# A change to a kernel

A Trainium2 kernel in raw Bass. Each change is traced through the code before it is run; then its result is given, and at the end why.

## The inputs

From the reference program:

~~~python
D_MODEL = 1024
BATCH = 1
SEQ = 1024
DEPTH = 1
GRID_W = 64
CTX_LEN = 256
MIX_W = D_MODEL
GDN_W = MIX_W // 2
GDN_DK = 128
GDN_DV = 128
GDN_HEADS = GDN_W // GDN_DV
SSM_W = MIX_W - GDN_W
SSM_HEADDIM = 64
SSM_HEADS = SSM_W // SSM_HEADDIM
SSM_GROUPS = 2
SSM_STATE = 128
SHORT_CONV = 3
CHUNK = 64
D_FF = ((8 * D_MODEL // 3 + 127) // 128) * 128
FFN_CONV = 3
EPS = 1e-6
GDN_SPLITS = (GDN_HEADS * GDN_DK, GDN_HEADS * GDN_DK, GDN_HEADS * GDN_DV, GDN_W, 2 * GDN_HEADS, 2 * GDN_HEADS)
SSM_SPLITS = (SSM_W, SSM_W, SSM_GROUPS * SSM_STATE, SSM_GROUPS * SSM_STATE, 2 * SSM_HEADS)
IN_DIM = sum(GDN_SPLITS) + sum(SSM_SPLITS)
GDN_CONV_CH = 2 * GDN_HEADS * GDN_DK + GDN_HEADS * GDN_DV
SSM_CONV_CH = SSM_W + 2 * SSM_GROUPS * SSM_STATE
D_RNN = 1024
RNN_BLOCKS = 8
RNN_BLOCK_W = D_RNN // RNN_BLOCKS
CONV_W = 4
LRU_C = 8.0
N_HEADS = 8
QK_NOPE = 128
QK_ROPE = 64
QK_DIM = QK_NOPE + QK_ROPE
V_DIM = 128
Q_LORA = 256
KV_LORA = 256
ROPE_THETA = 10000.0
Q_BLOCK = 128
def setup_inputs(seed=0):
    out = dict(first_inputs(seed))
    for name, value in second_inputs(seed + 1).items():
        if name != "x":
            out[name + "_2"] = value
    return out
def setup_inputs(seed=0):
    import zlib
    import numpy as np
    out = dict(_drawn_inputs(seed))
    spreads = {}
    factors = {'ctx': 3.374,
     'c_ctx': 3.836,
     'gdn_norm_g': 2.763,
     'ssm_conv_b': 3.003,
     'ssm_norm_g': 2.704,
     'ffn_conv_b': 3.46,
     'lru_ba_2': 64.0,
     'lru_bx_2': 38.251,
     'q_norm_g_2': 4.246,
     'kv_norm_g_2': 2.754,
     'qk_norm_q_g_2': 4.05,
     'qk_norm_k_g_2': 4.253,
     'router_bg_2': 18.594,
     'router_be_2': 15.554,
     'conv_b_2': 4.267}
    for name, (base, spread) in spreads.items():
        noise = np.random.default_rng([zlib.crc32(name.encode()), seed]).standard_normal(out[name].shape)
        drawn = base * np.exp(spread * noise) if base else spread * noise
        out[name] = jnp.asarray(drawn.astype(out[name].dtype))
    for name, factor in factors.items():
        out[name] = (out[name] * factor).astype(out[name].dtype)
    return out
~~~

## The kernel

This version passes the check below. Parts that the changes do not touch are left out, as marked.

~~~python
import numpy as np
from contextlib import ExitStack, contextmanager
import concourse.bass as bass
from concourse import mybir
from concourse.alu_op_type import AluOpType as ALU
F32 = mybir.dt.float32
I32 = mybir.dt.int32
U32 = mybir.dt.uint32
ACT = mybir.ActivationFunctionType
AX = mybir.AxisListType
P = 128
BANK = 512
D = 1024
KT = D // P
SEQ, CTX = 1024, 256
NX, NC = SEQ // P, CTX // P
NT = NX + NC
T = SEQ + CTX
# ... lines 19 to 26 left out
FT = DFF // P
GRID = 64
NH, NOPE, ROPE, DV = 8, 128, 64, 128
QK = NOPE + ROPE
LORA = 256
LT = LORA // P
# ... lines 33 to 71 left out
STAGE_NUMBERS = iter(range(1 << 30))
@contextmanager
def stage(nc, *names):
    number = next(STAGE_NUMBERS)
    sems = [nc.alloc_semaphore(f"{n}_s{number}") for n in names]
# ... lines 77 to 81 left out
    at = first
# ... lines 83 to 97 left out
def front(nc, S, io, x_stage, h, high, low, pj):
    GROUP, N_W, N_U, FIRST = BANK, 3, 3, 4
    with ExitStack() as ctx, stage(
# ... lines 101 to 103 left out
        rows_in, w_in = sems[:NT], sems[NT:NT + N_W]
# ... lines 105 to 247 left out
SLOTS = NT + NC
# ... lines 249 to 273 left out
        self.ws, self.ws_high, self.ws_low = [tile(f"ws_{n}", 32) for n in ("raw", "high", "low")]
        self.raw, self.high, self.low = [tile(f"first_{n}", P) for n in ("raw", "high", "low")]
def projections(nc, S, io, tri, high, low, pj):
    tiles = projection_tiles()
    MODS, M0 = 4 * KT, 2 * KT
    N, RING = len(tiles), 4
# ... lines 280 to 282 left out
    turned = [m for m, t in enumerate(tiles) if t.turns]
    stored = [m for m, t in enumerate(tiles) if t.feat is not None]
    convs = [m for m, t in enumerate(tiles) if t.conv is not None]
    with ExitStack() as ctx, stage(
# ... lines 287 to 290 left out
        w_in = sems[0:2]
        high_taken, w_split = sems[2:4]
        chunk_done, free = sems[4:7], sems[7:10]
        (convolved, activated, squared, summed, norms_taken, rooted, turn_done, turn_free) = sems[10:18]
        feat_out, tok_out = sems[18:22], sems[22:24]
        small_turned, small_taken, gates_in, act_done, gates_done, cols_full, cols_taken, cols_exp, rows_turned, rows_taken, record_done, gates_out, zeroed, mod_in0, mod_in1, c_in, c_ready, mod_used, chain = sems[24:]
# ... lines 297 to 300 left out
        parts = [(pj.high, pj.low), (tile("w_high1", [P, KT, P]), tile("w_low1", [P, KT, P]))]
# ... lines 302 to 304 left out
        raw, con = tile("raw", [P, 2, W2]), tile("con", [P, 2, W2])
        act_t = [tile(f"act{b}", [P, T]) for b in range(RING)]
        sq = tile("sq", [P, T])
# ... lines 308 to 685 left out
        self.S, self.H = tile(f"S{d}", GW), tile(f"H{d}", GW)
# ... lines 687 to 691 left out
def recurrences(nc, S, acc):
    names = DIRECTION_SEMS
    with ExitStack() as ctx, stage(nc, *[f"{n}_{d}" for d in range(2) for n in names], "chain", "zeroed",
                                *GATE_SEMS) as sems:
        sem = [DirectionSems(sems[d * len(names):(d + 1) * len(names)]) for d in range(2)]
        chain, zeroed = sems[2 * len(names):2 * len(names) + 2]
# ... lines 698 to 755 left out
        with nc.Block() as block:
# ... lines 757 to 969 left out
            def _(act):
# ... lines 971 to 978 left out
                def raw(s, d):
# ... lines 980 to 1314 left out
def rounded(ap):
    return ap.bitcast(mybir.dt.float32r)
def feature_tiles(w_dram):
    return w_dram.rearrange("(k p) m -> p k m", p=P)
class Source:
    def __init__(self, high, x, low):
        self.high, self.x, self.low = high, x, low
# ... lines 1322 to 1330 left out
def mix_out(nc, S, io, acc, mix, h, w_first, ff_parts, xT, spare, stream, ps_ff):
    FIRST = SEQ // (2 * P)
    with ExitStack() as ctx, stage(nc, "in0", "in1", "w_in0", "w_in1", "w_high_done", "w_split", "x_weighted", "y_gated", "o_gated", "summed",
# ... lines 1334 to 1341 left out
        loaded, w_in = [in0, in1], [w_in0, w_in1]
        tile = lambda n, shape: ctx.enter_context(nc.sbuf_tensor(n, shape, F32))
        w = w_first + [(tile(f"w_out_high{m}", [P, KT, P]), tile(f"w_out_low{m}", [P, KT, P])) for m in range(2, KT)]
        raw = [spare[:, 2 + b, :].rearrange("p (k c) -> p k c", c=P) for b in range(2)]
# ... lines 1346 to 1355 left out
        sq, y_rows = sqr, [y_row, acc_sq]
# ... lines 1357 to 1650 left out
IN2_X, IN2_Y, IN2_CQ, IN2_PE, IN2_GA, IN2_GB = 0, 1024, 2048, 2560, 2624, 3648
# ... lines 1652 to 1661 left out
def feed_forward(nc, S, io, parts, h, hidden, gu, xT, u, spare, stream, ps, tables, w_head, place):
    GATED, sets = 2 * FT, 4
    PARTS = [(0, 8), (8, 7), (15, 7)]
    N = GATED + len(PARTS) * KT
# ... lines 1666 to 1678 left out
    with ExitStack() as ctx, stage(nc, "w_in0", "w_in1", "high_taken", "w_split", "tile_done", "free0", "free1", "free2", "free3", "convolved", "activated", "zeroed", "slot_read", "hid_high", "hid_low", "x_in",
# ... lines 1680 to 1687 left out
        w_in, free = [w_in0, w_in1], [free0, free1, free2, free3]
# ... lines 1689 to 1691 left out
        raw = [as_weights(spare[:, 1 + b, :]) for b in range(2)]
# ... lines 1693 to 1702 left out
        lat, sq = spare, place
# ... lines 1704 to 1710 left out
        with nc.Block() as block:
            @block.sync
            def _(sp):
                for t in range(2, TOTAL):
                    if t >= 4:
                        sp.wait_ge(w_split, t - 3)
                    view, n = weights(t)
                    sp.dma_start(raw_of(t)[:, 0:n, :], view).then_inc(w_in[t % 2], 16)
                    if t == GATED:
                        sp.wait_ge(tile_done, GATED)
                        sp.dma_start(xT[:, :, :], stream).then_inc(x_in, 16)
                    if t == N + 2:
                        sp.wait_ge(tile_done, N)
                        sp.dma_start(ints, io["positions"][0, :].partition_broadcast(P)).then_inc(pos_in, 16)
                        sp.dma_start(w_head[:, :, :, :], io["w_head"][0]).then_inc(head_in, 16)
                sp.wait_ge(head_in, 16)
            @block.gpsimd
            def _(pool):
# ... lines 1729 to 1735 left out
                for t in range(2, TOTAL):
                    high, low = parts[t % 2]
                    n = weights(t)[1]
                    pool.wait_ge(w_in[t % 2], 16 * (t // 2))
                    pool.wait_ge(tile_done, t - 1)
                    nc.gpsimd.tensor_copy(rounded(high[:, 0:n, :]), raw_of(t)[:, 0:n, :]).then_inc(high_taken, 1)
                    pool.wait_ge(high_taken, t - 1)
                    nc.gpsimd.tensor_tensor(rounded(low[:, 0:n, :]), raw_of(t)[:, 0:n, :], high[:, 0:n, :], ALU.subtract).then_inc(w_split, 1)
                    if NORM + 3 <= t < NORM + 2 + KT:
                        collect(t - NORM - 2)
                pool.wait_ge(lat_squared, LT + 1)
                nc.gpsimd.tensor_tensor(sq[:, 1, :], sq[:, 1, :], sq[:, 2, :], ALU.add).then_inc(keys_joined, 1)
            @block.tensor
            def _(pe):
# ... lines 1750 to 1756 left out
                for t in range(N):
# ... lines 1758 to 1761 left out
                    if t >= 2:
                        pe.wait_ge(w_split, t - 1)
# ... lines 1764 to 1777 left out
                    last.then_inc(tile_done, 1)
                def token_sums():
                    wait_taken(pe, N - 1)
# ... lines 1781 to 1784 left out
                    last.then_inc(summed, 1)
# ... lines 1786 to 1790 left out
                def factor_spread():
                    pe.wait_ge(scaled, 1)
                    wait_taken(pe, N - 2)
# ... lines 1794 to 1809 left out
                def query_sums(m):
                    pe.wait_ge(lat_squared, LT + 2 + m)
# ... lines 1812 to 1819 left out
                for i in range(UN):
                    pe.wait_ge(w_split, N + i - 1)
                    if i < 2:
                        wait_taken(pe, N + i - sets)
# ... lines 1824 to 1840 left out
                    last.then_inc(tile_done, 1)
# ... lines 1842 to 1851 left out
            def _(act):
                def slots(part):
                    first, n = PARTS[part]
                    for k in range(n):
# ... lines 1856 to 1859 left out
                        else:
                            act.wait_ge(tile_done, LAST[part] + 1)
                        nc.scalar.activation(rounded(hidden.high[:, k, :]), gu[:, first + k, :], ACT.Copy).then_inc(hid_high, 1)
                act.wait_ge(zeroed, 1)
                for f in range(FT + 1):
# ... lines 1865 to 1867 left out
                    if f < FT:
                        act.wait_ge(tile_done, 2 * f + 1)
# ... lines 1870 to 1881 left out
                for m in range(KT):
                    wait_taken(act, NORM + m)
                    act.dma_start(stream[:, m, :], xT[:, m, :]).then_inc(x_out[m], 16)
                    if m >= 2:
                        act.wait_ge(collected, 2 * (m - 2) if m > 2 else 2)
                    nc.scalar.activation(squares[2 * (m % 2)], xT[:, m, :], ACT.Square).then_inc(squared, 1)
                    nc.scalar.activation(squares[2 * (m % 2) + 1], xT[:, m, :], ACT.Square, scale=S.vec[:, fg + m:fg + m + 1]).then_inc(squared, 1)
                    u_part(m)
                def latent(i):
                    act.wait_ge(tile_done, N + i + 1)
                    rows, out = ROPE if i == 0 else P, lat_ps[i % 2]
                    nc.scalar.activation(halves(sq[0:rows, i, :]), out[0:rows, :, :], ACT.Square).then_inc(lat_squared, 1)
# ... lines 1894 to 1906 left out
                nc.scalar.activation(rot[:, :], ang, ACT.Sin).then_inc(turned, 1)
# ... lines 1908 to 1913 left out
            def _(dve):
                link = Chain(dve, chain)
                ts, tt, stt = nc.vector.tensor_scalar, nc.vector.tensor_tensor, nc.vector.scalar_tensor_tensor
                def low(part):
                    first, n = PARTS[part]
                    for k in range(n):
                        dve.wait_ge(hid_high, slots_before[part] + k + 1)
                        tt(rounded(hidden.low[:, first + k, :]), gu[:, first + k, :], hidden.high[:, k, :], ALU.subtract).then_inc(hid_low, 1)
                nc.vector.memset(grid[:, :, :], 0.0).then_inc(zeroed, 1)
                for f in range(FT):
# ... lines 1924 to 1938 left out
                    dve.wait_ge(tile_done, 2 * f + 2)
# ... lines 1940 to 1943 left out
                def u_low_part(m):
                    dve.wait_ge(u_high, m + 1)
                    tt(rounded(u.low[:, m, :]), u.x[:, m, :], u.high[:, m, :], ALU.subtract).then_inc(u_low, 1)
                for t in range(GATED, N):
# ... lines 1948 to 1950 left out
                    dve.wait_ge(tile_done, t + 1)
# ... lines 1952 to 1955 left out
                    if t >= NORM:
                        wait_taken(dve, t)
                        ts(u.x[:, m, :], xT[:, m, :], both[:, m:m + 1], None, ALU.mult).then_inc(u_formed, 1)
# ... lines 1959 to 1967 left out
                dve.wait_ge(summed, 1)
                ts(den[:, 0, :], SUMS[:, 0:NX], 1.0 / D, EPS, ALU.mult, ALU.add)
                ts(st[:, 0, :], SUMS[:, 0:NX], 1.0 / D, EPS, ALU.mult, ALU.add).then_inc(mean_done, 1)
# ... lines 1971 to 1975 left out
                ts(st[:, 1, :], st[:, 1, :], 1.0 / D, EPS, ALU.mult, ALU.add).then_inc(mean_done, 1)
# ... lines 1977 to 1994 left out
                dve.wait_ge(turned, 1)
# ... lines 1996 to 2007 left out
                dve.wait_ge(lat_free, LT + 1)
                for m in range(LT):
                    tt(halves(lat[:, m, :]), halves(lat[:, m, :]), SPREAD[:, :, :], ALU.mult)
                dve.wait_ge(q_summed, LT)
                link(stt(den[:, 2, :], SUMS[:, 2 * NX:3 * NX], 1.0 / LORA, den[:, 0, :], ALU.mult, ALU.add))
                link(stt(den[:, 2, :], SUMS[:, 3 * NX:4 * NX], 1.0 / LORA, den[:, 2, :], ALU.mult, ALU.add))
                ts(tok[:, 0:NX], den[:, 2, :], EPS, None, ALU.mult)
HEAD_UNITS = [("k", 0), ("k", 1), ("q", 0), ("q", 1), ("q_rope", 0), ("q_rope", 1), ("keys", 0), ("keys", 1), ("v", 0), ("v", 1)]
UNITS_AT = {0: (0, 1), 1: (2, 3), 2: (4, 5), 3: (6, 7), 4: (8,), 5: (9,)}
SUMS_AT = {3: 0, 4: 4}
# ... lines 2018 to 2023 stand in the diff
    rot, kr, tok = tables.rot, tables.kr, tables.tok
# ... lines 2025 to 2044 stand in the diff
        tr, po, pj = bank("tr", 2), bank("po"), [bank(f"pj{b}") for b in range(2)]
        q_n, q_r, k_n, k_r = [lambda h, i=i: qk[:, h % 2, i, :] for i in range(4)]
        half = lambda c: slice(c * BANK, (c + 1) * BANK)
        with nc.Block() as block:
            @block.sync
            def _(sp):
                for h in range(1, NH):
# ... lines 2052 to 2057 stand in the diff
                    kind, c = HEAD_UNITS[j]
                    n = UPH * h + j
                    out, W = pj[n % 2], weights_of(h)
                    if j == 0 and h:
                        pe.wait_ge(w_in[h % 2], 16 * ((h + 1) // 2))
                    if n >= 2:
                        pe.wait_ge(free[n % 2], n // 2)
                    if kind in ("q", "q_rope", "k"):
                        i, first = {"q": (0, LT), "q_rope": (1, LT), "k": (2, 0)}[kind]
                        for m in range(LT):
                            last = nc.tensor.matmul(out[:, :], W[:, m, i, :], lat[:, first + m, half(c)], start=(m == 0), stop=(m == LT - 1))
                    elif kind == "v":
                        for t in range(4):
                            for m in range(LT):
                                at = (4 * c + t) * P
                                last = nc.tensor.matmul(out[:, t * P:(t + 1) * P], lat[:, m, at:at + P], W[:, m, 3, :],
# ... lines 2074 to 2077 left out
                    last.then_inc(unit_done, 1)
                def sums(h, first):
# ... lines 2080 to 2082 left out
                    if first:
                        last.then_inc(summed, 1)
                def scores(u):
# ... lines 2086 to 2089 left out
                    if u >= 2:
                        pe.wait_ge(exp_done, u - 1)
# ... lines 2092 to 2096 left out
                    if u == 0:
                        pe.wait_ge(mask_ready, 1)
                    nc.tensor.matmul(sc[u % 2][:, q_cols], rounded(one[:, :]), rounded(mask[:, :]), start=False, stop=True).then_inc(scores_done, 1)
                def turn(u):
                    pe.wait_ge(probs_done, u + 1)
                    if u >= 1:
                        pe.wait_ge(turned_out, u)
                    for t in range(units[u][1] + 1):
                        last = nc.tensor.transpose(tr[:, t * P:(t + 1) * P], p[u % 2][:, t * P:(t + 1) * P], S.ident)
                    last.then_inc(turned, 1)
                def values(u):
                    h, b = units[u]
                    pe.wait_ge(turned_out, u + 1)
                    if u >= 1:
                        pe.wait_ge(o_copied, u)
                    for t in range(b + 1):
                        last = nc.tensor.matmul(po[:, 0:P], v[h % 2][:, t, :], pT[u % 2][:, t * P:(t + 1) * P], start=(t == 0), stop=(t == b))
                    last.then_inc(pv_done, 1)
# ... lines 2115 to 2123 left out
                for u in range(U + 1):
# ... lines 2125 to 2128 left out
                    if following:
                        for j in UNITS_AT.get(at, ()):
                            head_unit(h + 1, j)
                        if at in SUMS_AT:
                            pe.wait_ge(o_copied, u - 1)
# ... lines 2134 to 2141 left out
            def _(act):
                def head_unit(h, j):
# ... lines 2144 to 2146 left out
                    if kind in ("q", "k"):
                        i, to, g = {"q": (0, q_n, "q_g_nope"), "k": (2, k_n, "k_g_nope")}[kind]
                        act.wait_ge(unit_done, n + 1)
# ... lines 2150 to 2157 left out
                    elif kind == "q_rope":
                        act.wait_ge(unit_done, n + 1)
                        nc.scalar.activation(sq[0:ROPE, 1, half(c)], src[0:ROPE, :], ACT.Square).then_inc(rope_squared, 1)
# ... lines 2161 to 2163 left out
                def root(h):
# ... lines 2165 to 2167 left out
                    nc.scalar.activation(sq[:, 2, :], sq[:, 2, :], ACT.Sqrt, scale=1.0 / QK).then_inc(rooted, 1)
                    act.wait_ge(sums_taken, h + 1)
                    nc.scalar.activation(norm[:, h % 2, :], norm[:, h % 2, :], ACT.Sqrt).then_inc(rooted, 1)
                def exponential(u):
                    h, b = units[u]
                    n = (b + 1) * P
                    act.wait_ge(max_done, u + 1)
                    if u >= 2:
                        act.wait_ge(turned, u - 1)
                    nc.scalar.activation(p[u % 2][:, 0:n], sc[u % 2][:, 0:n], ACT.Exp, bias=st[:, u % 2, 1:2],
                                         scale=norm[:, h % 2, b:b + 1], accum_out=st[:, u % 2, 2:3]).then_inc(exp_done, 1)
# ... lines 2179 to 2182 left out
                for u in range(U):
# ... lines 2184 to 2186 left out
                    for j in UNITS_AT.get(u % NX, ()) if h + 1 < NH else ():
                        head_unit(h + 1, j)
                    if u % NX == ROOT_AT and h + 1 < NH:
                        root(h + 1)
                    n = (b + 1) * P
                    act.wait_ge(turned, u + 1)
                    if u >= 2:
                        act.wait_ge(pv_done, u - 1)
                    nc.scalar.activation(pT[u % 2][:, 0:n], tr[:, 0:n], ACT.Copy).then_inc(turned_out, 1)
            @block.gpsimd
            def _(pool):
# ... lines 2198 to 2203 stand in the diff
                ts, tt, stt = nc.vector.tensor_scalar, nc.vector.tensor_tensor, nc.vector.scalar_tensor_tensor
                nc.vector.tensor_copy(rounded(one[:, :]), S.ident)
                nc.vector.tensor_copy(rounded(mask[:, :]), S.mat[:, MAT["neg1"], :]).then_inc(mask_ready, 1)
                def head_unit(h, j):
                    kind, c = HEAD_UNITS[j]
                    n = UPH * h + j
# ... lines 2210 to 2214 left out
                    elif kind == "v":
                        dve.wait_ge(unit_done, n + 1)
                        nc.vector.tensor_copy(v[h % 2][:, 4 * c:4 * c + 4, :].rearrange("p t c -> p (t c)"), src[:, :]).then_inc(done, 1)
                    elif kind == "keys":
                        dve.wait_ge(unit_done, n + 1)
                        tt(sq[:, 2, half(c)], src[:, :], tok_row[:, half(c)], ALU.add).then_inc(done, 1)
                def take_sums(h):
                    dve.wait_ge(summed, h + 1)
# ... lines 2223 to 2227 left out
                def divide_rotary(h):
                    tt(k_r(h), kr[:, :], sq[:, 2, :], ALU.mult).then_inc(head_ready, 1)
# ... lines 2230 to 2233 left out
                def maximum(u):
# ... lines 2235 to 2237 left out
                    stt(st[:, u % 2, 1:2], st[:, u % 2, 0:1], -1.0, norm[:, h % 2, b:b + 1], ALU.mult, ALU.mult).then_inc(max_done, 1)
# ... lines 2239 to 2248 left out
                for u in range(U + 1):
                    if u < U:
                        h, b = units[u]
                        n = (b + 1) * P
                        dve.wait_ge(exp_done, u + 1)
                        link(nc.vector.reciprocal(st[:, u % 2, 3:4], st[:, u % 2, 2:3]))
                        nc.vector.tensor_scalar(p[u % 2][:, 0:n], p[u % 2][:, 0:n], st[:, u % 2, 3:4], None, ALU.mult).then_inc(probs_done, 1)
                    if u + 1 < U:
                        maximum(u + 1)
                    if u % NX == 4 and u < U and h + 1 < NH:
                        take_sums(h + 1)
                    if u >= 1:
                        w_h, w_b = units[u - 1]
                        dve.wait_ge(pv_done, u)
                        nc.vector.tensor_copy(oT[:, w_h, w_b * P:(w_b + 1) * P], po[:, 0:P]).then_inc(o_copied, 1)
                    if u < U and h + 1 < NH:
                        for j in UNITS_AT.get(u % NX, ()):
                            head_unit(h + 1, j)
                        if u % NX == 5:
                            inverse(h + 1)
# ... lines 2269 to 2275 stand in the diff
    LAST_GATE = R + 2 * KT - 2
    def weights(t):
        if t < X:
            m, view = t // 2, (w_in2[:, :, IN2_GB:IN2_GB + D], feature_tiles(io["w_mla_o_2"]))[t % 2]
        elif t < Y:
            m, view = t - X, w_in2[:, :, IN2_X:IN2_X + D]
        elif t < R:
            m, view = t - Y, w_in2[:, :, IN2_Y:IN2_Y + D]
        elif t < W:
            m, view = (t - R) // 2, (w_in2[:, :, IN2_GA:IN2_GA + D], feature_tiles(io["w_rnn_o_2"]))[t % 2]
        else:
            m, view = t - W, feature_tiles(io["w_out_2"])
        return view[:, :, m * P:(m + 1) * P]
    def source(t):
        if t >= W:
            return merged_parts
        if t < X and t % 2:
            return o
        return xr_parts if R <= t and t % 2 else u
    with ExitStack() as ctx, stage(nc, "w_in0", "w_in1", "high_taken", "w_split", "tile_done", "free0", "free1", "o_high_done", "o_low_done",
                                   "lru_loaded", "lam_ready", "lam_exp", "lam_done", "gates_full",
                                   "sig_done", "exps_done", "mult_ready", "rooted", "scanned", "multiplied", "xr_high_done",
                                   "xr_low_done", "merged_done", "m_high_done", "m_low_done", "x_in", "spread", "router_in", "gw_ready",
                                   "x_done", "x_squared", "collected", "router_done", "expert_in", "half_done", "factor_in", "scaled", "gated", "chain") as (
            w_in0, w_in1, high_taken, w_split, tile_done, free0, free1, o_high_done, o_low_done, lru_loaded,
            lam_ready, lam_exp, lam_done, gates_full, sig_done, exps_done, mult_ready, rooted, scanned, multiplied, xr_high_done,
            xr_low_done, merged_done, m_high_done, m_low_done, x_in, spread, router_in, gw_ready, x_done, x_squared, collected, router_done, expert_in, half_done, factor_in, scaled, gated, chain):
# ... lines 2303 to 2310 stand in the diff
        ps = [ctx.enter_context(nc.psum_tensor(f"ps_br{b}", [P, 2, BANK], F32)) for b in range(2)]
        ps_lru = ctx.enter_context(nc.psum_tensor("ps_lru", [P, 2, 2 * BANK], F32))
        r, g, a, e2 = [lambda b, i=i: temps[:, 4 * b + i, :] for i in range(4)]
        row = [spare[:, 0, :], spare[:, 3, :]]
        squares, acc_sq = [temps[:, KT - 2 + b, :] for b in range(2)], xr[:, KT - 2, :]
        logits = ps_lru[:, 1, :].rearrange("p (n c) -> p n c", c=P)[:, :, 0:NG + NE]
# ... lines 2317 to 2319 left out
        whole = lambda ap: ap.rearrange("p a c -> p (a c)")
        lam0, ba, bx = VEC["lru_lambda_2"][0], VEC["lru_ba_2"][0], VEC["lru_bx_2"][0]
        cw, cb = VEC["conv_w_2"][0], VEC["conv_b_2"][0]
        lam = S.vec[:, lam0:lam0 + KT]
        flat = lambda n: lam_t[n][:, :]
# ... lines 2325 to 2333 stand in the diff
                    if t == X + 1:
                        wait_taken(sp, X - 1)
                        for j, n in enumerate(("lru_wa_2", "lru_wx_2")):
                            sp.dma_start(w_lru[j], io[n].rearrange("n k j -> k n j")).then_inc(lru_loaded, 16)
                    if t == W:
                        sp.wait_ge(tile_done, LAST_GATE + 1)
                        sp.dma_start(xT[:, :, :], stream).then_inc(x_in, 16)
                    if t == W + 1:
                        sp.wait_ge(tile_done, W)
                        sp.dma_start(first_experts[0][:, :], io["exp_w"][0:P, :]).then_inc(expert_in, 16)
                        sp.dma_start(routing[:, :], io["routing"]).then_inc(expert_in, 16)
                    if t == W + 3:
                        sp.dma_start(first_experts[1][:, :], io["exp_w"][STATIC * P:(STATIC + 1) * P, :]).then_inc(expert_in, 16)
                sp.wait_ge(expert_in, 48)
            @block.gpsimd
            def _(pool):
                def collect(m):
                    pool.wait_ge(x_squared, m + 1)
# ... lines 2352 to 2364 stand in the diff
                collect(KT - 2)
            @block.tensor
            def _(pe):
                def gates(n):
                    wait_taken(pe, X + n)
# ... lines 2370 to 2373 left out
                    for j in range(2):
                        for c in range(2):
                            last = nc.tensor.matmul(ps_lru[:, j, c * BANK:(c + 1) * BANK], w_lru[j][:, n, :],
                                                    xr[:, n, c * BANK:(c + 1) * BANK], start=True, stop=True)
                    last.then_inc(gates_full, 1)
                def sums(sq, tiles):
# ... lines 2380 to 2383 left out
                def router(m, tiles):
                    for n in tiles:
                        nc.tensor.matmul(logits[:, n, :], xT[:, m, n * P:(n + 1) * P], gw[:, m, :],
# ... lines 2387 to 2395 left out
                low_done = {G + 1: o_low_done, R + 1: xr_low_done, W: m_low_done}
                for t in range(N):
                    if t == W - 1:
                        pe.wait_ge(sig_done, KT)
                        for n in range(NX):
# ... lines 2401 to 2408 stand in the diff
                    def part(c, k, j):
                        w, x = factors[j]
                        return nc.tensor.matmul(ps[t % 2][:, c, :], rounded(w[:, k, :]), rounded(x[:, k, c * BANK:(c + 1) * BANK]),
                                                start=(k == 0 and j == 0), stop=(k == KT - 1 and j == 2))
                    if t < N - 1:
# ... lines 2414 to 2427 left out
                    last.then_inc(tile_done, 1)
# ... lines 2429 to 2440 left out
            def _(act):
# ... lines 2442 to 2459 left out
                def xr_high(m):
                    act.wait_ge(multiplied, m + 1)
                    nc.scalar.activation(rounded(xr_parts.high[:, m, :]), xr[:, m, :], ACT.Copy).then_inc(xr_high_done, 1)
# ... lines 2463 to 2465 left out
                nc.scalar.activation(factor[:, :], tables.factor[:, :], ACT.Copy).then_inc(factor_in, 1)
# ... lines 2467 to 2480 left out
                act.wait_ge(tile_done, LAST_GATE + 1)
                for m in range(KT):
                    act.wait_ge(merged_done, m + 1)
                    nc.scalar.activation(rounded(merged_parts.high[:, m, :]), merged[:, m, :], ACT.Copy).then_inc(m_high_done, 1)
                for m in range(KT - 1):
# ... lines 2486 to 2488 left out
                    nc.scalar.activation(acc_sq if m == 0 else squares[m % 2], xT[:, m, :], ACT.Square).then_inc(x_squared, 1)
                act.wait_ge(collected, KT - 3)
                for c in range(2):
                    at = slice(c * BANK, (c + 1) * BANK)
                    act.wait_ge(x_done, KT + c)
                    nc.scalar.activation(squares[(KT - 1) % 2][:, at], xT[:, KT - 1, at], ACT.Square).then_inc(x_squared, 1)
                nc.scalar.activation(flat("e")[:, 0:1], S.ones[:, 0:1], ACT.Sqrt)
            @block.vector
            def _(dve):
                tt, stt, ts = nc.vector.tensor_tensor, nc.vector.scalar_tensor_tensor, nc.vector.tensor_scalar
                link = Chain(dve, chain)
                def scale(t, to):
                    dve.wait_ge(tile_done, t + 1)
# ... lines 2502 to 2504 left out
                def convolve(m):
                    dve.wait_ge(tile_done, X + m + 1)
# ... lines 2507 to 2515 left out
                def unit(n):
# ... lines 2517 to 2523 left out
                    nc.vector.tensor_tensor_scan(xr[:, n, :], a(b), g(b), 0.0, ALU.mult, ALU.add).then_inc(scanned, 1)
                link(ts(flat("m"), lam, -1.0, 0.0, ALU.mult, ALU.max))
                stt(flat("e"), flat("m"), -2.0, lam, ALU.mult, ALU.subtract).then_inc(lam_ready, 1)
# ... lines 2527 to 2534 left out
                tt(gw[:, :, :], gw[:, :, :], over(S.vec[:, g0:g0 + KT], [P, KT, NG + NE]), ALU.mult).then_inc(gw_ready, 1)
                low_parts(nc, dve, o, o_high_done, o_low_done)
                dve.wait_ge(factor_in, 1)
                for m in range(KT):
                    scale(G + 2 * m, row[m % 2])
                    dve.wait_ge(gated, m + 1)
                    dve.wait_ge(tile_done, G + 2 * m + 2)
                    tt(halves(merged[:, m, :]), halves(row[m % 2]), ps[1][:, :, :], ALU.mult).then_inc(free[1], 1)
# ... lines 2543 to 2547 left out
                for m in range(KT):
# ... lines 2549 to 2551 left out
                    tt(xr[:, m, :], xr[:, m, :], row[m % 2], ALU.mult).then_inc(multiplied, 1)
                    if m >= 1:
                        dve.wait_ge(xr_high_done, m)
                        tt(rounded(xr_parts.low[:, m - 1, :]), xr[:, m - 1, :], xr_parts.high[:, m - 1, :], ALU.subtract).then_inc(xr_low_done, 1)
                dve.wait_ge(xr_high_done, KT)
                tt(rounded(xr_parts.low[:, KT - 1, :]), xr[:, KT - 1, :], xr_parts.high[:, KT - 1, :], ALU.subtract).then_inc(xr_low_done, 1)
                def merged_low(m):
                    dve.wait_ge(m_high_done, m + 1)
                    tt(rounded(merged_parts.low[:, m, :]), merged[:, m, :], merged_parts.high[:, m, :], ALU.subtract).then_inc(m_low_done, 1)
                for m in range(KT):
# ... lines 2562 to 2566 left out
                    dve.wait_ge(tile_done, R + 2 * m + 2)
                    tt(halves(row[m % 2]), halves(row[m % 2]), ps[1][:, :, :], ALU.mult).then_inc(free[1], 1)
                    wait_taken(dve, R + 2 * m + 1)
                    tt(merged[:, m, :], merged[:, m, :], row[m % 2], ALU.add).then_inc(merged_done, 1)
# ... lines 2571 to 2574 left out
                for m in range(KT):
                    link(stt(xT[:, m, :], xT[:, m, :], S.vec[:, fg + m:fg + m + 1], ps_lru[:, 0, :], ALU.mult, ALU.mult))
                    if m == KT - 1:
                        for c in range(2):
# ... lines 2579 to 2581 left out
                            else:
                                dve.wait_ge(tile_done, N)
                            tt(xT[:, m, at], xT[:, m, at], ps[m % 2][:, c, :], ALU.add).then_inc(x_done, 1)
                        break
                    dve.wait_ge(tile_done, W + m + 1)
# ... lines 2587 to 2606 left out
def experts(nc, S, io, xT, spare, w, routing, offset):
# ... lines 2608 to 2615 left out
    with ExitStack() as ctx, stage(
            nc, *[f"w13_in{n}" for n in range(6)], *[f"w2_in{n}" for n in range(6)], *[f"late_in{n}" for n in range(3)],
            *[f"x_in{n}" for n in range(3)], "y_out0", "y_out1", *[f"h_stored{t}" for t in range(NX)],
            *[f"tile_in{t}" for t in range(NX)], "turned", "rooted", "inverted", "scaled", "h_ready", "diff_ready", "exp_done", "counted", "chain", "hot_ready", "blocks_ready", "marks_ready", "spots_ready",
            "root_split", "shares_ready", "shares_done", "share_ready", "rounded_ready", "u_chain", "placed", "chosen", "ranked", "table_done", "tok_found", "tok_spread", "tok_ready", "table_ready", "over_ready", "over_done", "over_share_ready", "over_found", "over_spread", "over_tok_ready", "weights_ready", "x_taken",
            "xT_ready", "h_done", "s_ready", "g_ready", "g_turned", "gT_ready", "y_done", "y_ready", "added", "out_stored") as sems:
        w13_in, w2_in, late_in, x_in, y_out = sems[0:6], sems[6:12], sems[12:15], sems[15:18], sems[18:20]
        h_stored, tile_in = sems[20:28], sems[28:36]
        (turned, rooted, inverted, scaled, h_ready, diff_ready, exp_done, counted, chain, hot_ready, blocks_ready, marks_ready, spots_ready,
         root_split, shares_ready, shares_done, share_ready, rounded_ready, u_chain, placed, chosen, ranked, table_done, tok_found, tok_spread, tok_ready, table_ready, over_ready, over_done, over_share_ready, over_found, over_spread, over_tok_ready, weights_ready, x_taken,
         xT_ready, h_done, s_ready, g_ready, g_turned, gT_ready, y_done, y_ready, added, out_stored) = sems[36:]
        at = lambda n, shape, where, dt=F32: nc.alloc_sbuf_tensor_at(f"mo_{n}", shape, dt, offset=where)
        low, middle, top_place = offset["oT"] + UNIT * 4, offset["uT"] + 2 * UNIT * 4, offset["o_high"] + UNIT * 4
# ... lines 2629 to 2661 left out
        rank, whole, past, first, high = [tile(n, [P, 2 * NX]) for n in ("rank", "whole", "past", "first", "high")]
# ... lines 2663 to 2700 left out
        with nc.Block() as block:
            @block.sync
            def _(sp):
# ... lines 2704 to 2719 left out
                sp.wait_ge(turned, NX)
# ... lines 2721 to 2738 left out
                for t in range(NX):
                    for n in range(2):
                        sp.dma_start(y_back(t)[:, n * D:(n + 1) * D],
                                     S.y_dram[n * SEQ + t * P:n * SEQ + (t + 1) * P, :]).then_inc(tile_in[t], 16)
# ... lines 2743 to 2747 left out
            def _(pool):
                gtt, gts = nc.gpsimd.tensor_tensor, nc.gpsimd.tensor_scalar
                link = Chain(pool, u_chain)
                nc.gpsimd.tensor_copy(rounded(under_tri[:, :]), S.mat[:, MAT["before"], :]).then_inc(rounded_ready, 1)
# ... lines 2752 to 2782 left out
                def gather(b):
                    n = rank_of(b)
                    for c in range(QUARTERS):
                        rows = over_tok[:, c, n:n + 1] if is_late(b) else tok[:, c, n:n + 1]
                        nc.gpsimd.indirect_dma_start(
                            out=x[b % 3][:, c * SEGMENT:(c + 1) * SEGMENT], out_offset=None, in_=h_quarters, in_offset=bass.IndirectOffsetOnAxis(
                                ap=rows, axis=0), bounds_check=QUARTERS * SEQ - 1, oob_is_err=False).then_inc(x_in[b % 3], 16)
                def scatter(b):
                    n = rank_of(b)
                    rows = over_table[:, n:n + 1] if is_late(b) else table[:, n:n + 1]
                    nc.gpsimd.indirect_dma_start(
                        out=S.y_dram, out_offset=bass.IndirectOffsetOnAxis(ap=rows, axis=0), in_=y[b % 2],
                        in_offset=None, bounds_check=2 * SEQ - 1, oob_is_err=False).then_inc(y_out[b % 2], 16)
# ... lines 2796 to 2814 left out
            def _(pe):
# ... lines 2816 to 2826 left out
                for t in range(NX):
# ... lines 2828 to 2833 left out
                    last.then_inc(turned, 1)
# ... lines 2835 to 2899 left out
            def _(act):
                nc.scalar.activation(rinv[:, :], mean_square, ACT.Sqrt).then_inc(rooted, 1)
                for t in range(NX):
                    act.wait_ge(turned, t + 1)
# ... lines 2904 to 2910 left out
                nc.scalar.activation(prob[:, 1, :], prob[:, 1, :], ACT.Exp).then_inc(exp_done, 1)
# ... lines 2912 to 2933 left out
            def _(dve):
# ... lines 2935 to 3051 left out
                dve.wait_ge(exp_done, 1)
# ... lines 3053 to 3070 left out
                for t in range(NX):
                    dve.wait_ge(tile_in[t], 48)
                    link(stt(h_back(t), y_back(t)[:, 0:D], gates[:, t:t + 1], h_back(t), ALU.mult, ALU.add))
                    stt(h_back(t), y_back(t)[:, D:2 * D], gates[:, NX + t:NX + t + 1], h_back(t), ALU.mult, ALU.add).then_inc(added, 1)
def build_program(nc, io):
    with ExitStack() as ctx:
        dram = lambda n, shape: nc.dram_tensor(n, shape, F32, kind="Internal").ap()
        tile = lambda n, shape, dt=F32: ctx.enter_context(nc.sbuf_tensor(n, shape, dt))
        S = Shared()
        S.mat, S.vec, S.row = tile("mat", [P, NMAT, P]), tile("vec", [P, NVEC]), tile("row", [P, NROW])
        lvl_at = nc.sbuf_base
        S.lvl = tile("lvl", [P, 2 * LEVELS + 1, SP])
        S.mod, S.fac, S.first_norm = tile("mod", [P, 2, 48]), tile("fac", [P, 3, KT]), tile("first_norm", [P, NX])
        S.query_eps = S.mod[:, 1, 2 * KT:6 * KT].rearrange("p (t h) -> p t h", h=GH)
        S.xT_dram = dram("xT_scratch", (P, KT, SEQ))
        S.z_dram = dram("z_scratch", (P, 2 * GH, SEQ))
        S.feat_dram = dram("feat_scratch", (P, N_FEAT, SLOTS * P))
        S.tok_dram = dram("tok_scratch", (P, N_TOK, SLOTS * P))
        S.small_dram = dram("small_scratch", (P, SLOTS, 2, NSMALL))
        S.rows_dram = dram("rows_scratch", (24, SLOTS * P))
        S.xn_dram = dram("xn_scratch", (SEQ, D))
        S.h_dram = dram("h_scratch", (SEQ, D))
        S.y_dram = dram("y_scratch", (2 * SEQ, D))
        S.ident, S.ones = S.mat[:, MAT["ident"], :], S.mat[:, MAT["ones"], :]
# ... lines 3095 to 3106 left out
        stream = S.xT_dram
        bytes_of = lambda kt: kt * SEQ * 4
        offset = {}
# ... lines 3110 to 3114 left out
        def source(n, high, x, place, kt=KT):
            at = lambda part, where, kt: nc.alloc_sbuf_tensor_at(f"{n}_{part}", [P, kt, SEQ], F32, offset=offset[where])
            return Source(at("high", high, KT), x, at("low", place, kt))
# ... lines 3118 to 3120 left out
        xT, spare = acc[:, 0:KT, :], acc[:, KT:SLOTS, :]
        with features("ffn_high"), ExitStack() as banks:
            place = nc.alloc_sbuf_tensor_at("ff_parts", [P, 4, KT, P], F32, offset=offset["ffn_high"] + bytes_of(KT + FT))
            ff_parts = [(place[:, 2 * b, :, :], place[:, 2 * b + 1, :, :]) for b in range(2)]
            h = source("ffn_in", "ffn_high", xT, "stream")
            ps_ff = [banks.enter_context(nc.psum_tensor(f"ps_ff{b}", [P, 2, BANK], F32)) for b in range(4)]
            with features("mixT"):
                mix = source("mix", "ffn_high", None, "mixT")
                mix_out(nc, S, io, acc, mix, h, ff_parts, ff_parts, xT, spare, stream, ps_ff)
            with features("guT", FT) as guT, nc.sbuf_tensor("ff_parts_place", [P, 4, KT, P], F32):
                at = lambda n, shape, where: nc.alloc_sbuf_tensor_at(n, shape, F32, offset=where)
                uT = at("uT_features", [P, KT, SEQ], offset["guT"])
                u = source("u", "stream", uT, "guT")
                tables = Tables(at, offset["guT"] + bytes_of(KT))
                w_head = at("first_head", [P, LT, 4, P], offset["ffn_high"] + bytes_of(5))
                feed_forward(nc, S, io, ff_parts, h, source("hidden", "ffn_high", guT, "guT", FT), guT, xT, u, spare, stream, ps_ff,
                             tables, w_head, at("ff_place", [P, KT, SEQ], offset["ffn_high"]))
        with features("oT") as oT, features("uT"):
            at = lambda n, where: nc.alloc_sbuf_tensor_at(n, [P, UNIT], F32, offset=where)
# ... lines 3140 to 3153 stand in the diff
        experts(nc, S, io, xT, spare, [[w[2 * q], w[2 * q + 1]] for q in range(3)], routing, offset)
def _columns(a):
    return a.reshape(-1, P).T
def _constants():
    i, j = np.arange(P)[:, None], np.arange(P)[None, :]
# ... lines 3159 to 3177 left out
def _layout(a):
# ... lines 3179 to 3192 left out
    for n, to in (("qk_norm_q_g_2", "q_g"), ("qk_norm_k_g_2", "k_g")):
# ... lines 3194 to 3201 left out
    for n, (at, w) in VEC.items():
# ... lines 3203 to 3206 left out
    for n, (at, w) in ROW.items():
        rows[0, at:at + w] = row[n]
    w_in = f("w_in")
# ... lines 3210 to 3216 left out
    w_in_2, w_uq, w_ukv = f("w_in_2"), f("w_uq_2"), f("w_ukv_2")
# ... lines 3218 to 3245 left out
    io = {n[3:-5]: nc.dram_tensor(n, v.shape, mybir.dt.from_np(v.dtype), kind="ExternalInput").ap()
          for n, v in arrays.items()}
# ... lines 3248 to 3251 left out
~~~

## The check

Each version is built for the chip and then run in the instruction-level simulator with its race detector on. The run must end, and the outputs must be finite and agree with the reference within bounds. A version can fail by a data race, a semaphore race, a deadlock, NaN or inf, wrong values, a read of memory that it has not written, or a refusal by the build. The simulator fills memory that was never written with NaN and refuses most reads of bytes that still belong to an earlier tile.

## Change 1, to the kernel above

~~~diff
--- before.py
+++ after.py
@@ -2018,6 +2018,13 @@
 ROOT_AT = 4
 VALUES = HEAD_UNITS.index(("v", 0))
 BLOCK_ORDER = [7, 0, 6, 1, 5, 2, 4, 3]
+def branch_raw(spare):
+    return [spare[:, 1 + b, :].rearrange("p (k c) -> p k c", c=P) for b in range(2)]
+def branch_parts(nc, at):
+    place = lambda n, b, i: nc.alloc_sbuf_tensor_at(f"{n}{b}", [P, KT, P], F32, offset=at + (2 * b + i) * D * 4)
+    return [(place("w_br_high", b, 0), place("w_br_low", b, 1)) for b in range(2)]
+def branch_first(io, t):
+    return (feature_tiles(io["w_in_2"])[:, :, IN2_GB:IN2_GB + P], feature_tiles(io["w_mla_o_2"])[:, :, 0:P])[t]
 def mla_heads(nc, S, io, lat, tables, qk, oT, w_head):
     scale, UPH = float(QK) ** -0.5, len(HEAD_UNITS)
     units = [(h, b) for h in range(NH) for b in BLOCK_ORDER]
@@ -2025,20 +2032,23 @@
     U = len(units)
     with ExitStack() as ctx, stage(
             nc, "w_in0", "w_in1", "unit_done", "free0", "free1", "rope_squared", "squared", "joined", "summed", "sums_taken", "rooted", "tok_spread", "head_ready", "scores_done",
-            "max_done", "exp_done", "probs_done", "turned", "turned_out", "pv_done", "o_copied", "mask_ready", "chain") as sems:
+            "max_done", "exp_done", "probs_done", "turned", "turned_out", "pv_done", "o_copied", "mask_ready", "next_in0", "next_in1", "next_high", "next_split", "chain") as sems:
         w_in, free = sems[0:2], sems[3:5]
         unit_done = sems[2]
         (rope_squared, squared, joined, summed, sums_taken, rooted, tok_spread, head_ready, scores_done, max_done, exp_done, probs_done, turned, turned_out,
-         pv_done, o_copied, mask_ready, chain) = sems[5:]
+         pv_done, o_copied, mask_ready, next_in0, next_in1, next_high, next_split, chain) = sems[5:]
+        next_in, raw = [next_in0, next_in1], branch_raw(lat)
         tile = lambda n, shape: ctx.enter_context(nc.sbuf_tensor(f"mh_{n}", shape, F32))
         bank = lambda n, banks=1: ctx.enter_context(nc.psum_tensor(f"mh_{n}", [P, banks * BANK], F32))
-        w = [tile(f"w{b}", [P, LT, 4, P]) for b in range(2)]
         weights_of = lambda h: w_head if h == 0 else w[h % 2]
         tok_row = oT[:, NH - 1, :]
         v = [tile(f"v{b}", [P, NX, DV]) for b in range(2)]
-        sq = tile("sq", [P, 3, SEQ])
         p = [tile("p_large", [P, SEQ]), tile("p_small", [P, BANK])]
         pT = [tile("pT_large", [P, SEQ]), tile("pT_small", [P, BANK])]
+        parts_at = nc.sbuf_base
+        w = [tile(f"w{b}", [P, LT, 4, P]) for b in range(2)]
+        sq = tile("sq", [P, 3, SEQ])
+        parts = branch_parts(nc, parts_at)
         st, norm = tile("st", [P, 2, 4]), tile("norm", [P, 2, NX])
         one, mask = tile("one", [P, P]), tile("mask", [P, P])
         sc = [bank("sc_large", 2), bank("sc_small")]
@@ -2052,6 +2062,9 @@
                     if h >= 3:
                         sp.wait_ge(unit_done, UPH * (h - 1))
                     sp.dma_start(w[h % 2][:, :, :, :], io["w_head"][h]).then_inc(w_in[h % 2], 16)
+                sp.wait_ge(unit_done, UPH * NH)
+                for t in range(2):
+                    sp.dma_start(raw[t][:, :, :], branch_first(io, t)).then_inc(next_in[t], 16)
             @block.tensor
             def _(pe):
                 def head_unit(h, j):
@@ -2198,6 +2211,14 @@
                 for h in range(NH):
                     pool.wait_ge(squared, 3 * (h + 1))
                     nc.gpsimd.tensor_tensor(sq[0:ROPE, 0, :], sq[0:ROPE, 0, :], sq[0:ROPE, 1, :], ALU.add).then_inc(joined, 1)
+                pool.wait_ge(unit_done, UPH * NH)
+                pool.wait_ge(summed, NH)
+                for t, (high, low) in enumerate(parts):
+                    pool.wait_ge(next_in[t], 16)
+                    nc.gpsimd.tensor_copy(rounded(high[:, :, :]), raw[t][:, :, :]).then_inc(next_high, 1)
+                    pool.wait_ge(next_high, t + 1)
+                    nc.gpsimd.tensor_tensor(rounded(low[:, :, :]), raw[t][:, :, :], high[:, :, :], ALU.subtract).then_inc(next_split, 1)
+                pool.wait_ge(next_split, 2)
             @block.vector
             def _(dve):
                 link = Chain(dve, chain)
@@ -2269,7 +2290,8 @@
                             divide_keys(h + 1)
                         elif u % NX == 6:
                             divide_rotary(h + 1)
-def branch(nc, S, io, u, o, merged, merged_parts, xr, xr_parts, temps, xT, spare, stream, first_experts, routing, tables, gw):
+    return parts, parts_at
+def branch(nc, S, io, u, o, merged, merged_parts, xr, xr_parts, temps, xT, spare, stream, first_experts, routing, tables, gw, parts, parts_at):
     w_in2 = feature_tiles(io["w_in_2"])
     G, X, Y, R, W = 0, 2 * KT, 3 * KT, 4 * KT, 6 * KT
     N = 7 * KT
@@ -2303,8 +2325,8 @@
         w_in, free = [w_in0, w_in1], [free0, free1]
         wait_taken = lambda eng, t: eng.wait_ge(free[t % 2], t // 2 + 1)
         tile = lambda n, shape: ctx.enter_context(nc.sbuf_tensor(n, shape, F32))
-        raw = [spare[:, 1 + b, :].rearrange("p (k c) -> p k c", c=P) for b in range(2)]
-        parts = [(tile(f"w_br_high{b}", [P, KT, P]), tile(f"w_br_low{b}", [P, KT, P])) for b in range(2)]
+        raw = branch_raw(spare)
+        tile("w_br_place", [P, (parts_at + 4 * D * 4 - nc.sbuf_base) // 4])
         lam_t = {n: tile(f"lam_{n}", [P, KT]) for n in ("e", "m", "q", "z", "z2", "p")}
         fac = tile("lam_fac", [P, 3, KT])
         factor = tile("row_factor", [P, SEQ])
@@ -2325,9 +2347,9 @@
         with nc.Block() as block:
             @block.sync
             def _(sp):
-                for t in range(N):
-                    if t >= 2:
-                        sp.wait_ge(w_split, t - 1)
+                for t in range(2, N):
+                    if t >= 4:
+                        sp.wait_ge(w_split, t - 3)
                     sp.dma_start(raw[t % 2][:, :, :], weights(t)).then_inc(w_in[t % 2], 16)
                     if t == 2:
                         sp.dma_start(gw[:, :, :], io["router_w"].rearrange("(k p) m -> p k m", p=P)).then_inc(router_in, 16)
@@ -2352,13 +2374,12 @@
                     if m >= 2:
                         pool.wait_ge(collected, m - 1)
                     nc.gpsimd.tensor_tensor(acc_sq, acc_sq, squares[m % 2], ALU.add).then_inc(collected, 1)
-                for t in range(N):
+                for t in range(2, N):
                     high, low = parts[t % 2]
-                    pool.wait_ge(w_in[t % 2], 16 * (t // 2 + 1))
-                    if t >= 2:
-                        pool.wait_ge(tile_done, t - 1)
+                    pool.wait_ge(w_in[t % 2], 16 * (t // 2))
+                    pool.wait_ge(tile_done, t - 1)
                     nc.gpsimd.tensor_copy(rounded(high[:, :, :]), raw[t % 2][:, :, :]).then_inc(high_taken, 1)
-                    pool.wait_ge(high_taken, t + 1)
+                    pool.wait_ge(high_taken, t - 1)
                     nc.gpsimd.tensor_tensor(rounded(low[:, :, :]), raw[t % 2][:, :, :], high[:, :, :], ALU.subtract).then_inc(w_split, 1)
                     if t > W + 2:
                         collect(t - W - 2)
@@ -2401,8 +2422,8 @@
                             last = nc.tensor.matmul(ps_lru[:, 0, n * P:(n + 1) * P], S.first_norm[:, n:n + 1].to_broadcast([P, P]), S.ident,
                                                     start=True, stop=True)
                         last.then_inc(spread, 1)
-                    pe.wait_ge(w_split, t + 1)
                     if t >= 2:
+                        pe.wait_ge(w_split, t - 1)
                         wait_taken(pe, t - 2)
                     (w_high, w_low), src = parts[t % 2], source(t)
                     factors = ((w_high, src.high), (w_high, src.low), (w_low, src.high))
@@ -3140,14 +3161,14 @@
             w = {0: at("mo_w00", offset["oT"])}
             with nc.sbuf_tensor("tables_place", [P, 3 * SEQ + 2 * NX], F32):
                 with nc.sbuf_tensor("qk", [P, 2, 4, SEQ], F32) as qk:
-                    mla_heads(nc, S, io, spare, tables, qk, oT, w_head)
+                    parts, parts_at = mla_heads(nc, S, io, spare, tables, qk, oT, w_head)
             with features("merged") as merged:
                 with features("o_high") as temps:
                     w[1] = at("mo_w01", offset["o_high"])
                     routing = nc.alloc_sbuf_tensor_at("routing", [P, NROUTING], F32, offset=ROUTING_AT)
                     gw = nc.alloc_sbuf_tensor_at("router_gw", [P, KT, NG + NE], F32, offset=lvl_at)
                     branch(nc, S, io, u, source("o", "o_high", oT, "oT"), merged, source("merged", "uT", merged, "merged"), oT,
-                           source("xr", "o_high", oT, "oT"), temps, xT, spare, stream, [w[0], w[1]], routing, tables, gw)
+                           source("xr", "o_high", oT, "oT"), temps, xT, spare, stream, [w[0], w[1]], routing, tables, gw, parts, parts_at)
         for n in range(2):
             w[2 + n] = at(f"mo_w1{n}", offset["uT"] + n * UNIT * 4)
             w[4 + n] = at(f"mo_w2{n}", offset["stream"] + n * UNIT * 4)
~~~

### Trace

1. The diff, hunk by hunk.
   - Three helpers: `branch_raw` (slots 1 and 2 of `spare`), `branch_parts` (four 4096-byte tensors at a given address), `branch_first` (the DRAM views for weights 0 and 1).
   - `mla_heads`: four new semaphores `next_in0`, `next_in1`, `next_high`, `next_split`; `w` and `sq` are allocated after `pT`; `parts_at = nc.sbuf_base` is taken between them.
   - Sync: two extra loads into `raw[0]`, `raw[1]`.
   - GpSimd: two split pairs into `parts`, then a wait on `next_split`.
   - `mla_heads` returns `parts, parts_at`; `branch` takes them.
   - `branch` allocates only `w_br_place` where it allocated four weight tiles; its sync, GpSimd and PE loops start or wait two tiles later.
   - `build_program` passes the values on.

2. New loads. `raw[t]` is `lat[:, 1]` and `lat[:, 2]`. Can a matmul still read `lat`? The "q", "q_rope", "k" and "v" units read it, and each ends with `last.then_inc(unit_done, 1)`. There are 10 units per head and 8 heads; `sp.wait_ge(unit_done, UPH * NH)` needs all 80. TensorE matmuls complete in program order, so the 80th increment covers every such read. The loads are closed by that wait.

3. Weight views. For t=0, `weights` gives `IN2_GB` columns, m=0; for t=1, `w_mla_o_2`, m=0. `branch_first` gives the same two views. Each `next_in[t]` carries one DMA, and `wait_ge(next_in[t], 16)` is its full count, so neither load can borrow increments from the other.

4. Split inside `mla_heads`. Each part is 8*128*4 = 4096 bytes, and `w` is two tiles of 2*4*128*4 = 4096 bytes. Hence high0 lies on `w[0]`, low0 on `w[1]`, high1 on `sq[:, 0]`, low1 on `sq[:, 1]`; `sq[:, 2]` is not covered. The reads of `w` end with `unit_done` 80, and the printed sums increment follows through `summed`, waited at `NH`. The GpSimd `joined` adds sit behind `squared`, and `summed`, which GpSimd waits for at `NH`, likely follows `joined`. The helper lines that name the operands of `sums` are left out. On the printed lines the overlay is safe at this point. `next_high` then orders the subtract after the copy, with values 1 and 2.

5. Operands. The GpSimd instructions use SBUF operands only, fp32, on 128 partitions. The Trainium skill's PSUM page bars GpSimd from PSUM, and no PSUM operand appears. Legal.

6. Counters in `branch`. Sync: t=2 and t=3 wait for nothing, as raw 0 and 1 were consumed before; t=4 waits `w_split` 1, which is the split of t=2. GpSimd: t=2 waits `w_in[0]` 16 and `tile_done` 1; t=3 waits `w_in[1]` 16 and `tile_done` 2; t=55 waits 16*27, and slot 1 has had t=3..55 odd, 27 loads. `high_taken` at t=2 is 1 = t-1. PE: t=2 waits `w_split` 1 and t=55 waits 54; increments total 54. No count is off by one.

7. Does the memory of `parts` survive into `branch`? Let B be `nc.sbuf_base` after `tables_place`. Inside it, `qk` is `[P, 2, 4, SEQ]`: 8*1024*4 = 32768 bytes. Then in `mla_heads`: `v` 2*4096 = 8192, `p` 4096+2048, `pT` 4096+2048. That makes 20480. So `parts_at` = B + 53248, and the parts end at B + 69632.

8. What stands there in `branch`? `qk` has gone, and at the same indentation come `features("merged") as merged` and `features("o_high") as temps`. The body of `features` is left out, but `bytes_of` is kt*SEQ*4, `temps` is indexed up to `4 * b + i` = 7, and `merged` by m up to 7, so each needs 8 slots, 32768 bytes. Is the placement a rising stack? `ff_parts` sits at `ffn_high` + `bytes_of(KT + FT)` and tables at `guT` + `bytes_of(KT)`; with `oT` and `uT` 8 slots each, that second address is where `tables_place` begins. It is consistent.

9. So `merged` covers B..B+32768 and `o_high` covers B+32768..B+65536. `w_br_place` is sized (B+69632 - (B+65536))/4 = 1024 floats, which reserves only the final 4096 bytes of the parts. The rest falls in `o_high`: (53248-32768)/4096 = 5, so high0 is slot 5, low0 slot 6, high1 slot 7, and low1 is in `w_br_place`. The placeholder reserves upward from the base only and cannot protect the lower three.

10. Are those slots in use at the same time? `source("o", "o_high", oT, "oT")` puts `o.high`, 8 slots, on `o_high`. `source(t)` returns `o` when `t < X and t % 2`, so t=1,3,...,15 read `o.high[:, 5..7]` as the moving operand, while the even tiles read high0 and low0 from slots 5 and 6.

11. First trips. PE at t=0 has no wait on `w_split` any more and reads `parts[0]`. ScalarE must write `o.high` so that `o_low_done` can be reached, which t=1 needs. Its first lines are left out, so whether it waits for t=0 is not visible. If it does not, its writes to slots 5 and 6 race with the t=0 weight reads.

12. The next access does not depend on those lines. GpSimd at t=2 waits `tile_done` 1 (t=0 finished) and `w_in[0]`, then writes high0 = slot 5. PE at t=1 has its own wait for `o_low_done` and reads `o.high[:, 5, :]` and the stationary high1 in slot 7. Does anything order that t=2 write after the t=1 reads? `pool.wait_ge(tile_done, t - 1)` asks only for 1, and t=1 raises it to 2. Nothing does. The write of low0 to slot 6 is unordered in the same way. DVE also reads `o.high` in `low_parts`, with no wait on it by GpSimd. Separately, ScalarE's write of slot 7 destroys high1, needed at t=1, so the numbers would be wrong too.

13. Later trips repeat it: `r, g, a, e2` for b=1 use slots 4..7, `squares` use 6 and 7, and `xr_parts.high` covers all eight, each while weights are being split into slots 5..7.

14. Weighing. Loads, counts and the split within `mla_heads` hold. The fault is the address: three of the four weight buffers of `branch` lie under `temps`. Wrong values would follow, but the unordered accesses to those bytes come within the first tiles and the race detector meets them before any output is compared. The forecast is a data race.

Verdict before the run: it fails with a data race (chance of passing: 6 in 100).

### Result

The version passed the check. It also gave the right result on a Trainium2 chip.

## Why change 1 passed

A near version read memory that it had not written, or went out of bounds:

~~~text
RuntimeError: Attempt to read data for sbuf tensor w_br_high0_9_20192 (id: 193) accessed memory that's potentially conflicting with
  - w_br_high0_7_17043 (line 2025, 
~~~

From that version to this one:

~~~diff
--- before.py
+++ after.py
@@ -2022,6 +2022,5 @@
     return [spare[:, 1 + b, :].rearrange("p (k c) -> p k c", c=P) for b in range(2)]
 def branch_parts(nc, at):
-    number = next(STAGE_NUMBERS)
-    place = lambda n, b, i: nc.alloc_sbuf_tensor_at(f"{n}{b}_{number}", [P, KT, P], F32, offset=at + (2 * b + i) * D * 4)
+    place = lambda n, b, i: nc.alloc_sbuf_tensor_at(f"{n}{b}", [P, KT, P], F32, offset=at + (2 * b + i) * D * 4)
     return [(place("w_br_high", b, 0), place("w_br_low", b, 1)) for b in range(2)]
 def branch_first(io, t):
@@ -2292,6 +2291,6 @@
                         elif u % NX == 6:
                             divide_rotary(h + 1)
-    return parts_at
-def branch(nc, S, io, u, o, merged, merged_parts, xr, xr_parts, temps, xT, spare, stream, first_experts, routing, tables, gw, parts_at):
+    return parts, parts_at
+def branch(nc, S, io, u, o, merged, merged_parts, xr, xr_parts, temps, xT, spare, stream, first_experts, routing, tables, gw, parts, parts_at):
     w_in2 = feature_tiles(io["w_in_2"])
     G, X, Y, R, W = 0, 2 * KT, 3 * KT, 4 * KT, 6 * KT
@@ -2327,5 +2326,5 @@
         wait_taken = lambda eng, t: eng.wait_ge(free[t % 2], t // 2 + 1)
         tile = lambda n, shape: ctx.enter_context(nc.sbuf_tensor(n, shape, F32))
-        raw, parts = branch_raw(spare), branch_parts(nc, parts_at)
+        raw = branch_raw(spare)
         tile("w_br_place", [P, (parts_at + 4 * D * 4 - nc.sbuf_base) // 4])
         lam_t = {n: tile(f"lam_{n}", [P, KT]) for n in ("e", "m", "q", "z", "z2", "p")}
@@ -3163,5 +3162,5 @@
             with nc.sbuf_tensor("tables_place", [P, 3 * SEQ + 2 * NX], F32):
                 with nc.sbuf_tensor("qk", [P, 2, 4, SEQ], F32) as qk:
-                    parts_at = mla_heads(nc, S, io, spare, tables, qk, oT, w_head)
+                    parts, parts_at = mla_heads(nc, S, io, spare, tables, qk, oT, w_head)
             with features("merged") as merged:
                 with features("o_high") as temps:
@@ -3170,5 +3169,5 @@
                     gw = nc.alloc_sbuf_tensor_at("router_gw", [P, KT, NG + NE], F32, offset=lvl_at)
                     branch(nc, S, io, u, source("o", "o_high", oT, "oT"), merged, source("merged", "uT", merged, "merged"), oT,
-                           source("xr", "o_high", oT, "oT"), temps, xT, spare, stream, [w[0], w[1]], routing, tables, gw, parts_at)
+                           source("xr", "o_high", oT, "oT"), temps, xT, spare, stream, [w[0], w[1]], routing, tables, gw, parts, parts_at)
         for n in range(2):
             w[2 + n] = at(f"mo_w1{n}", offset["uT"] + n * UNIT * 4)
~~~

Two things could break: the place of the four preloaded weight parts, and the tensors through which `branch` reads them.

Place, with A as the base after `oT` and `uT`: `tables_place` takes (3*1024+16)*4 = 12352 bytes, `qk` 32768, `v`, `p` and `pT` 20480, so `parts_at` is A+65600. `with features("merged") as merged:` is level with `with nc.sbuf_tensor("tables_place"`, so both regions are released first. `merged` and `o_high`, eight 4096-byte slots each, end at A+65536. `w_br_place` then gets (65600+16384-65536)/4 = 4112 floats, 16448 bytes: all four parts, and `lam_t` begins after them. Before the overlay, `unit_done` 80 and `summed` 8 guard the reuse of `w` and `sq`.

Handles: the near version called `branch_parts` a second time in `branch`, under new names. Its message says that a read of `w_br_high0_9` conflicts with `w_br_high0_7`: same address, but the split had been written through the first tensor. By the checker's rule, bytes belong to the tile that wrote them. `return parts, parts_at`, with `parts` passed into `branch`, makes PE read the very tensors GpSimd wrote. The read refused is likely that of t=0, whose split `branch` no longer does.

The trace in hindsight. Step 8 went wrong: "`qk` has gone, and at the same indentation come `features("merged")`" kept `tables_place` alive. The printed indentation puts `features("merged")` level with `tables_place`, not inside it, so `merged` starts 12352 bytes lower than assumed. A second clue was printed: ScalarE copies `tables.factor` into `factor`, and DVE waits `factor_in` before it forms `merged`, which fits `merged` lying over the tables.

Step 9 then carried that base into its sum: 1024 floats for `w_br_place`, where 4112 is right. The diff's formula was meant to cover four parts, and a result of one part should have sent the reader back to the base. The overlaps in steps 10 to 13, the race, and the second fault in step 12 (slot 7 destroying high1) do not exist in this version. Step 14 rests on them, so its statement that three of the four weight buffers lie under `temps` is false as well. Steps 2 to 6 hold, and their counts recount correctly. No step asked whether the parts are read under the names that wrote them, which is what the near version got wrong.

To carry over. When buffers are placed at a saved address and handed to a later stage, recompute both stages' bases from the indentation of the `with` blocks, and check that the later stage reads through the same tensor objects that were written.
